# A change to a kernel

A Trainium2 kernel in Tile. Each change is traced through the code before it is run; then its result is given, and at the end why.

## The reference

~~~python
import jax, jax.numpy as jnp
from jax import lax
import numpy as np
D_MODEL = 1024
BATCH = 1
SEQ = 1024
DEPTH = 1
GRID_W = 64
N_ATT_HEADS = 8
ATT_HEAD_DIM = 64
D_ATT = N_ATT_HEADS * ATT_HEAD_DIM
WIN_H_MAX = 8
WIN_W = 16
Q_BLOCK_W = 16
KV_BLOCK_W = Q_BLOCK_W + WIN_W
N_COL_BLOCKS = GRID_W // Q_BLOCK_W
D_REC = D_MODEL
N_REC_BLOCKS = 16
REC_BLOCK = D_REC // N_REC_BLOCKS
CONV_W = 4
LRU_C = 8.0
N_DIR = 2
D_FF = 4 * D_MODEL
EPS = 1e-6
D_IN = 3 * D_ATT + 2 * D_REC + 2 * D_MODEL
SPLITS = [int(v) for v in np.cumsum([D_ATT, D_ATT, D_ATT, D_REC, D_REC, D_MODEL])]
kernel_name = "hybrid_natten_rglru_gated_encoder"
def rms_norm(x, g):
    x32 = x.astype(jnp.float32)
    y = x32 * lax.rsqrt(jnp.mean(x32 * x32, axis=-1, keepdims=True) + EPS)
    return (y * g.astype(jnp.float32)).astype(x.dtype)
def neighbourhood_attention(q, k, v, rpb):
    b, s, h, dh = q.shape
    rows = s // GRID_W
    kh = min(WIN_H_MAX, rows)
    r = np.arange(rows)
    row_start = np.clip(r - kh // 2, 0, rows - kh)
    row_idx = row_start[:, None] + np.arange(kh)[None, :]
    n = np.arange(N_COL_BLOCKS)
    col_start = np.clip(n * Q_BLOCK_W - WIN_W // 2, 0, GRID_W - KV_BLOCK_W)
    col_idx = col_start[:, None] + np.arange(KV_BLOCK_W)[None, :]
    qc = n[:, None] * Q_BLOCK_W + np.arange(Q_BLOCK_W)[None, :]
    win_start = np.clip(qc - WIN_W // 2, 0, GRID_W - WIN_W)
    kc = col_idx[:, None, :]
    valid = (kc >= win_start[..., None]) & (kc < win_start[..., None] + WIN_W)
    d_row = row_idx - r[:, None] + (WIN_H_MAX - 1)
    d_col = np.clip(kc - qc[..., None], -(WIN_W - 1), WIN_W - 1) + (WIN_W - 1)
    scale = ATT_HEAD_DIM ** -0.5
    q_blk = (q * scale).reshape(b, rows, N_COL_BLOCKS, Q_BLOCK_W, h, dh).transpose(0, 4, 1, 2, 3, 5)
    k_grid = k.reshape(b, rows, GRID_W, h, dh).transpose(0, 3, 1, 2, 4)
    v_grid = v.reshape(b, rows, GRID_W, h, dh).transpose(0, 3, 1, 2, 4)
    ri = row_idx[:, None, :, None]
    ci = col_idx[None, :, None, :]
    kg = k_grid[:, :, ri, ci]
    vg = v_grid[:, :, ri, ci]
    scores = jnp.einsum('bhrnqd,bhrnikd->bhrnqik', q_blk, kg).astype(jnp.float32)
    bias = rpb.astype(jnp.float32)[:, d_row[:, None, None, :, None], d_col[None, :, :, None, :]]
    scores = scores + bias[None]
    scores = jnp.where(valid[:, :, None, :], scores, -1e30)
    probs = jax.nn.softmax(scores, axis=(-2, -1)).astype(v.dtype)
    out = jnp.einsum('bhrnqik,bhrnikd->bhrnqd', probs, vg)
    return out.transpose(0, 2, 3, 4, 1, 5).reshape(b, s, h * dh)
def centred_depthwise_conv(u, w, bias):
    s = u.shape[1]
    left = CONV_W // 2
    right = CONV_W - 1 - left
    up = jnp.pad(u, ((0, 0), (left, right), (0, 0)))
    out = bias
    for j in range(CONV_W):
        out = out + up[:, j:j + s] * w[j]
    return out
def block_diag_linear(u, w, b):
    bsz, s, c = u.shape
    ub = u.reshape(bsz, s, N_REC_BLOCKS, REC_BLOCK)
    return jnp.einsum('bsnc,ncd->bsnd', ub, w).reshape(bsz, s, c) + b
def rg_lru(u, w_a, b_a, w_i, b_i, lam, reverse):
    r_gate = jax.nn.sigmoid(block_diag_linear(u, w_a, b_a)).astype(jnp.float32)
    i_gate = jax.nn.sigmoid(block_diag_linear(u, w_i, b_i))
    log_a = -LRU_C * r_gate * jax.nn.softplus(-lam.astype(jnp.float32))
    a = jnp.exp(log_a)
    mult = jnp.sqrt(jnp.maximum(-jnp.expm1(2.0 * log_a), 0.0))
    bx = mult * (i_gate * u).astype(jnp.float32)
    def combine(c1, c2):
        a1, b1 = c1
        a2, b2 = c2
        return a1 * a2, a2 * b1 + b2
    _, h = lax.associative_scan(combine, (a, bx), axis=1, reverse=reverse)
    return h.astype(u.dtype)
def setup_inputs(seed: int = 0) -> dict:
    key = jax.random.key(seed)
    ks = jax.random.split(key, 20)
    f32 = jnp.float32
    nrm = lambda k, shape, fan_in: jax.random.normal(k, shape, f32) * (fan_in ** -0.5)
    x = jax.random.normal(ks[0], (BATCH, SEQ, D_MODEL), f32)
    ln1_g = 1.0 + 0.05 * jax.random.normal(ks[1], (DEPTH, D_MODEL), f32)
    w_in = nrm(ks[2], (DEPTH, D_MODEL, D_IN), D_MODEL)
    b_in = 0.02 * jax.random.normal(ks[3], (DEPTH, D_IN), f32)
    rpb = 0.02 * jax.random.normal(ks[4], (DEPTH, N_ATT_HEADS, 2 * WIN_H_MAX - 1, 2 * WIN_W - 1), f32)
    w_att_o = nrm(ks[5], (DEPTH, D_ATT, D_MODEL), D_ATT)
    conv_w = nrm(ks[6], (DEPTH, CONV_W, D_REC), CONV_W)
    conv_b = 0.02 * jax.random.normal(ks[7], (DEPTH, D_REC), f32)
    w_rg_a = nrm(ks[8], (DEPTH, N_DIR, N_REC_BLOCKS, REC_BLOCK, REC_BLOCK), REC_BLOCK)
    b_rg_a = 0.02 * jax.random.normal(ks[9], (DEPTH, N_DIR, D_REC), f32)
    w_rg_i = nrm(ks[10], (DEPTH, N_DIR, N_REC_BLOCKS, REC_BLOCK, REC_BLOCK), REC_BLOCK)
    b_rg_i = 0.02 * jax.random.normal(ks[11], (DEPTH, N_DIR, D_REC), f32)
    a_c = jax.random.uniform(ks[12], (DEPTH, N_DIR, D_REC), f32, 0.9, 0.999)
    a0 = a_c ** (1.0 / LRU_C)
    lru_lambda = jnp.log(a0) - jnp.log1p(-a0)
    w_rec_o = nrm(ks[13], (DEPTH, D_REC, D_MODEL), D_REC)
    w_out = nrm(ks[14], (DEPTH, D_MODEL, D_MODEL), D_MODEL)
    ln2_g = 1.0 + 0.05 * jax.random.normal(ks[15], (DEPTH, D_MODEL), f32)
    w_ff1 = nrm(ks[16], (DEPTH, D_MODEL, D_FF), D_MODEL)
    w_ff2 = nrm(ks[17], (DEPTH, D_FF, D_MODEL), D_FF)
    lnf_g = 1.0 + 0.05 * jax.random.normal(ks[18], (D_MODEL,), f32)
    return {"x": x, "ln1_g": ln1_g, "w_in": w_in, "b_in": b_in, "rpb": rpb,
            "w_att_o": w_att_o, "conv_w": conv_w, "conv_b": conv_b,
            "w_rg_a": w_rg_a, "b_rg_a": b_rg_a, "w_rg_i": w_rg_i, "b_rg_i": b_rg_i,
            "lru_lambda": lru_lambda, "w_rec_o": w_rec_o, "w_out": w_out,
            "ln2_g": ln2_g, "w_ff1": w_ff1, "w_ff2": w_ff2, "lnf_g": lnf_g}
def reference(x, ln1_g, w_in, b_in, rpb, w_att_o, conv_w, conv_b, w_rg_a, b_rg_a,
              w_rg_i, b_rg_i, lru_lambda, w_rec_o, w_out, ln2_g, w_ff1, w_ff2, lnf_g):
    b, s, _ = x.shape
    for l in range(DEPTH):
        h = rms_norm(x, ln1_g[l])
        z = h @ w_in[l] + b_in[l]
        q, k, v, u, y_branch, g_att, g_rec = jnp.split(z, SPLITS, axis=-1)
        q = q.reshape(b, s, N_ATT_HEADS, ATT_HEAD_DIM)
        k = k.reshape(b, s, N_ATT_HEADS, ATT_HEAD_DIM)
        v = v.reshape(b, s, N_ATT_HEADS, ATT_HEAD_DIM)
        y_att = neighbourhood_attention(q, k, v, rpb[l]) @ w_att_o[l]
        u = centred_depthwise_conv(u, conv_w[l], conv_b[l])
        h_fwd = rg_lru(u, w_rg_a[l, 0], b_rg_a[l, 0], w_rg_i[l, 0], b_rg_i[l, 0], lru_lambda[l, 0], False)
        h_bwd = rg_lru(u, w_rg_a[l, 1], b_rg_a[l, 1], w_rg_i[l, 1], b_rg_i[l, 1], lru_lambda[l, 1], True)
        y_rec = ((h_fwd + h_bwd) * jax.nn.gelu(y_branch)) @ w_rec_o[l]
        mixed = jax.nn.sigmoid(g_att) * y_att + jax.nn.sigmoid(g_rec) * y_rec
        x = x + mixed @ w_out[l]
        h2 = rms_norm(x, ln2_g[l])
        x = x + jnp.square(jax.nn.relu(h2 @ w_ff1[l])) @ w_ff2[l]
    return rms_norm(x, lnf_g)
_drawn_inputs = setup_inputs
def setup_inputs(seed=0):
    import zlib
    import numpy as np
    out = dict(_drawn_inputs(seed))
    spreads = {}
    factors = {'rpb': 37.053, 'b_rg_a': 34.065, 'b_rg_i': 25.203}
    for name, (base, spread) in spreads.items():
        noise = np.random.default_rng([zlib.crc32(name.encode()), seed]).standard_normal(out[name].shape)
        drawn = base * np.exp(spread * noise) if base else spread * noise
        out[name] = __import__('jax').numpy.asarray(drawn.astype(out[name].dtype))
    for name, factor in factors.items():
        out[name] = (out[name] * factor).astype(out[name].dtype)
    return out
~~~

## The kernel

This version passes the check below. Parts that the changes do not touch are left out, as marked.

~~~python
import numpy as np
import concourse.bass as bass
from concourse import mybir
F32 = mybir.dt.float32
F32R = mybir.dt.float32r
AF = mybir.ActivationFunctionType
ALU = mybir.AluOpType
AX = mybir.AxisListType
P = 128
S = 1024
D = 1024
KD = 8
# ... lines 13 to 17 left out
NSLOT = 51
NW = 9
# ... lines 20 to 27 left out
COL_START = [0, 8, 24, 32]
BASE = [0, 4]
class VT:
    def __init__(self, name, shape, dt, tag):
        self.name, self.shape, self.dt, self.tag = name, tuple(shape), dt, tag
        self.writes, self.reads, self.ops, self.acc = [], [], set(), []
        self.real = None
        self.slot = None
    def view(self):
        return VA(self, (), tuple((0, n) for n in self.shape), tuple(range(len(self.shape))))
    def __getitem__(self, key):
        return self.view()[key]
    def rearrange(self, *a, **k):
        return self.view().rearrange(*a, **k)
class VA:
    def __init__(self, base, chain, box, dims):
        self.base, self.chain, self.box, self.dims = base, chain, box, dims
    def __getitem__(self, key):
# ... lines 46 to 48 left out
        if dims is not None:
            box, nd = list(box), []
            for i, d in enumerate(dims):
                k = key[i] if i < len(key) else slice(None)
                lo, hi = box[d]
                if isinstance(k, int):
                    box[d] = (lo + k, lo + k + 1)
                else:
                    if k.step is None or k.step == 1:
                        a, b, _ = k.indices(hi - lo)
                        box[d] = (lo + a, lo + b)
                    nd.append(d)
            box, dims = tuple(box), tuple(nd)
        return VA(self.base, self.chain + (("i", key),), box, dims)
    def rearrange(self, pat, **kw):
        return VA(self.base, self.chain + (("r", pat, kw),), self.box, None)
    def real(self):
        v = self.base.real
# ... lines 67 to 69 left out
    def free(self):
        n = 1
        for lo, hi in self.box[1:]:
            n *= hi - lo
# ... lines 74 to 76 left out
SETS = {"Sigmoid": ("sig",), "Tanh": ("sig", "exp", "gelu"), "Exp": ("exp",), "Sqrt": ("sqrt",),
        "Gelu_apprx_tanh": ("gelu",)}
class Op:
    __slots__ = ("eng", "meth", "args", "kw", "pos", "idx", "preds", "npred", "succ", "cost", "alloc", "sets",
                 "start", "end", "ready", "tiles", "bytes", "why", "sim")
class Plan:
    def __init__(self, slots):
# ... lines 84 to 86 left out
        self.late, self.rlate, self.gated = 1e9, 2, False
    def engine(self, name):
        return _Eng(self, name)
    def add(self, eng, meth, args, kw):
        op = Op()
        op.eng, op.meth, op.pos, op.idx = eng, meth, self.pos - self.boost, len(self.ops)
        args = [a.view() if isinstance(a, VT) else a for a in args]
        kw = {k: (a.view() if isinstance(a, VT) else a) for k, a in kw.items()}
        op.args, op.kw = args, kw
        out = kw.get("out", args[0] if args else None)
        wr = [v for v in (out, kw.get("accum_out")) if isinstance(v, VA)]
        rd = [v for v in list(args) + list(kw.values()) if isinstance(v, VA) and all(v is not w for w in wr)]
        op.preds, op.alloc, op.succ = {}, [], []
        op.why = ""
        for v in rd + wr:
            if v.base.tag in ("pm", "pa"):
                for o in v.base.acc:
                    if o.eng != eng:
                        op.preds[o.idx] = 1
                v.base.acc.append(op)
        for v in rd:
            for o, b in v.base.writes:
                if _hit(b, v.box):
                    op.preds[o.idx] = 1
            v.base.reads.append((op, v.box))
            v.base.ops.add(op.idx)
        for v in wr:
            t = v.base
            if not t.ops:
                op.alloc.append(t)
                t.first = op.idx
                if t.tag == "t":
                    self.talloc.append(op.idx)
                elif t.tag not in "scd":
                    if t.tag in self.last_alloc:
                        op.preds.setdefault(self.last_alloc[t.tag], 0)
                    self.last_alloc[t.tag] = op.idx
            for o, b in t.writes:
                if _hit(b, v.box):
                    op.preds[o.idx] = 1
            for o, b in t.reads:
                if o is not op and _hit(b, v.box):
                    op.preds[o.idx] = 1
            t.writes = [(o, b) for o, b in t.writes if not all(x[0] >= y[0] and x[1] <= y[1]
                                                              for x, y in zip(b, v.box))]
            t.writes.append((op, v.box))
            t.ops.add(op.idx)
        op.preds.pop(op.idx, None)
        if eng == "pe":
# ... lines 136 to 142 stand in the diff
        op.sets = None
        n = wr[0].free() if wr else 0
        psum = any(v.base.tag in ("pm", "pa") for v in rd)
        aps = sum(1 for k in ("scale", "bias") if isinstance(kw.get(k), VA))
        if eng == "pe":
            f32 = isinstance(args[1], VA) and args[1].base.dt == F32
            op.cost = (n * 0.84 if meth == "transpose" else (52 if wr[0].box[0][0] else n * 1.68) if f32 else n * 0.417) + 2.6
        elif eng == "act":
            op.cost = n / 1.2 + (50 if psum else 94) + (93 if aps else 0) + (93 if "accum_out" in kw else 0)
            fn = args[2].name if hasattr(args[2], "name") else str(args[2]).split(".")[-1]
            op.sets = SETS.get(fn)
            if op.sets:
                if self.last_tab is not None:
                    op.preds.setdefault(self.last_tab, 0)
                self.last_tab = op.idx
        elif eng == "dve":
            two = meth in ("tensor_copy", "tensor_scalar") and not psum
            aps = sum(1 for a in args[2:] if isinstance(a, VA) and a.free() == 1)
# ... lines 161 to 163 left out
        elif eng == "pool":
# ... lines 165 to 168 left out
        if meth == "dma_start":
            v = (wr + rd)[0]
# ... lines 171 to 174 left out
    def solve(self):
# ... lines 176 to 185 left out
        engs = ("pe", "act", "dve", "pool", "sp")
# ... lines 187 to 192 left out
        dma = [0.0]
# ... lines 194 to 199 left out
        def retry():
            while wait:
# ... lines 202 to 204 left out
                for _, i in todo:
# ... lines 206 to 208 left out
        def admit(op):
            for t in op.alloc:
                if t.slot is None:
# ... lines 212 to 216 left out
                    elif not free[t.tag]:
# ... lines 218 to 235 left out
        while done < len(ops):
# ... lines 237 to 249 left out
            if best is None:
                raise RuntimeError("no order: slots exhausted " + str([(k, v.pos, v.eng, v.meth) for k, v in parked.items()]) + str([(ops[i].pos, ops[i].eng, ops[i].meth, [t.name for t in ops[i].alloc]) for _, i in wait][:8]) + str(sorted({(t.name, left[id(t)]) for o in ops for t in o.tiles if t.tag == "t" and t.slot is not None and left[id(t)] > 0})) + str(ops[self.talloc[tnext[0]]].pos))
# ... lines 252 to 306 left out
def emit(tc, x, prm, wst, wv, wg, watt, wrec, wout, wff1, wff2, tb, bv, lnf, out):
    nc = tc.nc
    from contextlib import ExitStack
    plan = Plan({"t": NSLOT - NW, "w": NW, "s": 48, "pm": 2, "pa": 4, "c": 64, "d": 72})
    pe, act, dve, pool, sp = [plan.engine(e) for e in ("pe", "act", "dve", "pool", "sp")]
    with ExitStack() as ctx:
        uid = [0]
        def nm(s):
            uid[0] += 1
            return f"{s}_{uid[0]}"
        def T(name, dt=F32, shape=(P, 1024)):
            return VT(nm(name), shape, dt, "t")
        def C(name, shape):
            return VT(nm(name), shape, F32, "c")
        def s1(name):
            return VT(nm(name), (P, 1), F32, "s")
        def Dr(name):
            return VT(nm(name), (P, 1024), F32, "d")
        def PM():
            return VT(nm("pm"), (P, 1024), F32, "pm")
        def PA():
            return VT(nm("pa"), (P, 512), F32, "pa")
# ... lines 329 to 333 left out
        def SD(pos, fn, boost=0.0):
            side.append((pos, len(side), fn, boost))
        class Obj:
            pass
        def split(dst_hi, dst_lo, src):
            act.activation(dst_hi, src, AF.Copy)
            dve.tensor_sub(dst_lo, src, dst_hi)
        def wjob(src, shape, use, lead=(22.0, 9.3, 9.0), on_dve=False, tag="w", stag="w"):
            o = Obj()
            def dma():
                o.st = VT(nm("ws"), shape, F32, stag)
                sp.dma_start(o.st, src)
            def hi():
                o.hi = VT(nm("wh"), shape, F32R, tag)
                if on_dve:
                    dve.tensor_copy(o.hi, o.st)
                else:
                    act.activation(o.hi, o.st, AF.Copy)
            def lo():
                o.lo = VT(nm("wl"), shape, F32R, tag)
                dve.tensor_sub(o.lo, o.st, o.hi)
            SD(use - lead[0], dma)
            SD(use - lead[1], hi, 8.0)
            SD(use - lead[2], lo, 8.0)
            return o
# ... lines 359 to 361 left out
        epst = C("epst", [P, 1])
# ... lines 363 to 374 left out
        def softplus():
            lam = pr[:, PC["lam"]:PC["lam"] + 16]
            t0 = C("sp0", [P, 16])
# ... lines 378 to 397 left out
        def rstd_chain(ss, s):
            a = s1("na")
            r = s1("nr")
            u = s1("nu")
            dve.tensor_scalar(a, ss, 1.0 / D, EPS, ALU.mult, ALU.add)
            dve.reciprocal(r, s)
            dve.tensor_scalar(u, r, r, a, ALU.mult, ALU.mult)
            dve.tensor_scalar(u, u, -0.5, 1.5, ALU.mult, ALU.add)
            dve.tensor_mul(r, r, u)
            return r
# ... lines 408 to 436 left out
        def ob_put(dst, src, c0, u):
            cs = slice(u * P, (u + 1) * P)
# ... lines 439 to 454 left out
        def put_D(F, t, ob):
            a, b = F[t], F[t - 4]
            lo, hi = slice(0, 4), slice(4, 8)
# ... lines 458 to 464 left out
        def pjob(o, srcs, p0, p1):
            def dma(j):
                st = VT(nm("ws"), (P, 8, P), F32, "w")
                setattr(o, "w%d" % j, st)
                sp.dma_start(st, srcs[j])
# ... lines 470 to 484 left out
            def sp_(src, nh, nl):
                h, l = T("sh", F32R, (P, 8, P)), T("sl", F32R, (P, 8, P))
                setattr(o, nh, h)
                setattr(o, nl, l)
                split(h, l, getattr(o, src))
# ... lines 490 to 508 left out
        def prod(o, a, ob, b, bank, ev, boost=5.0):
            h = Obj()
            for kk in range(2):
                def run(kk=kk):
                    if kk == 0:
                        h.ps = VT(nm("pm"), (P, 512), F32, "pm") if bank else PA()
                    hi, lo = o.lhs[a]()
                    for k in (2 * kk, 2 * kk + 1):
                        bh, bl = ob[b]["h"][kk][:, k % 2, :], ob[b]["l"][kk][:, k % 2, :]
                        pe.matmul(h.ps, hi[:, k, :], bh, start=(k == 0), stop=False)
                        pe.matmul(h.ps, hi[:, k, :], bl, start=False, stop=False)
                        pe.matmul(h.ps, lo[:, k, :], bh, start=False, stop=(k == 3))
                last = M(run)
            SD(last + 0.1, lambda: ev(o, h.ps), boost)
        lft, rgt = slice(0, 512), slice(512, 1024)
# ... lines 524 to 545 left out
        def pairs(srcs, stores, ob, pre):
            ps_ = []
            for st in stores:
                o = Obj()
                o.r0, o.store = None, st
                ps_.append(o)
            st = here()
            for i in range(pre):
                pjob(ps_[i], srcs[i], st + 4 * i, st + 4 * pre + 10 * i)
            for i0 in range(0, pre, 2):
                g = ps_[i0:min(i0 + 2, pre)]
                for o in g:
                    prod(o, "A11", ob, "B11", 1, ev1, 30.0)
                for o in g:
                    prod(o, "A12", ob, "B21", 1, ev2, 30.0)
            for i, o in enumerate(ps_):
                if i >= pre:
                    pjob(o, srcs[i], here(), here() + 2)
                    prod(o, "A11", ob, "B11", 1, ev1, 10.0)
                prod(o, "S2", ob, "T2", 0, ev6)
                if i >= pre:
                    prod(o, "A12", ob, "B21", 1, ev2)
                prod(o, "S3", ob, "T3", 0, ev7)
                prod(o, "A22", ob, "T4", 0, ev4)
                prod(o, "S1", ob, "T1", 0, ev5)
                prod(o, "S4", ob, "B22", 0, ev3)
        def here():
            return len(main)
# ... lines 574 to 593 left out
        for i in range(4):
            o = Obj()
            wvj.append(o)
            def dma(i=i, o=o):
                o.st = T("ws", F32, (P, 2, 512))
                sp.dma_start(o.st, wv[i])
            def sp_(i=i, o=o):
                o.hi = T("wh", F32R, (P, 2, 512))
                o.lo = T("wl", F32R, (P, 2, 512))
                if i in WD:
                    dve.tensor_copy(o.hi, o.st)
                else:
                    act.activation(o.hi, o.st, AF.Copy)
                dve.tensor_sub(o.lo, o.st, o.hi)
# ... lines 608 to 616 left out
        def put_0(t):
            F1[t] = T("F", F32, (P, 8, P))
            cs = slice(t * P, (t + 1) * P)
            for b in range(2):
                pt = PA()
                ks = range(4 * b, 4 * b + 4)
# ... lines 623 to 655 left out
        for t in range(8):
            def vq(t=t, o=Obj()):
                def run(q):
                    if q == 0:
                        o.ps = PM()
                    ps = o.ps[:, :512]
                    w = wvj[q]
                    for p, wp in (("h", "hi"), ("h", "lo"), ("l", "hi")):
                        for k in (2 * q, 2 * q + 1):
                            pe.matmul(ps, hT.at(p, k, t * P, P), getattr(w, wp)[:, k % 2, :],
                                      start=(k == 0 and p + wp == "hhi"), stop=(k == 7 and p == "l"))
                    if q == 3:
                        if t % 2 == 0:
                            vsb[t // 2] = T("v", F32, (P, 2, 512))
                        dve.tensor_add(vsb[t // 2][:, t % 2, :], ps, bvb)
                        if t % 2 == 0:
                            vd[t // 2] = VT(nm("vd"), (4, P, 512), F32, "d")
                        for n in range(4):
                            for rr in range(2):
                                p0 = rr * 64 + COL_START[n]
                                r0 = (2 * (t % 2) + rr) * 32
                                sp.dma_start(vd[t // 2][n, r0:r0 + 32, :], vsb[t // 2][p0:p0 + 32, t % 2, :])
# ... lines 678 to 698 left out
        def tprod(w, objs, kk=KD, wsel=None):
            o = Obj()
            for k in range(kk):
                def run(k=k):
                    if k == 0:
                        o.ps = PM()
                    wh = w.hi if wsel is None else w.hi[:, wsel]
                    wl = w.lo if wsel is None else w.lo[:, wsel]
                    for b in range(2):
                        c = slice(b * 512, (b + 1) * 512)
                        pe.matmul(o.ps[:, c], wh[:, k, :], objs.at("h", k, b * 512, 512), start=(k == 0), stop=False)
                    for b in range(2):
                        c = slice(b * 512, (b + 1) * 512)
                        pe.matmul(o.ps[:, c], wh[:, k, :], objs.at("l", k, b * 512, 512), start=False, stop=False)
                    for b in range(2):
                        c = slice(b * 512, (b + 1) * 512)
                        pe.matmul(o.ps[:, c], wl[:, k, :], objs.at("h", k, b * 512, 512), start=False, stop=(k == kk - 1))
                o.last = M(run)
            return o
        qs, kh, kl = [None] * 4, [None] * 4, [None] * 4
# ... lines 719 to 766 left out
        tiles = []
# ... lines 768 to 803 left out
        def a_av(o):
# ... lines 805 to 813 left out
            if o.n == 3:
# ... lines 815 to 819 left out
                if o.hd == 1 and o.hf == 1:
                    attd[o.m] = Dr("attd")
                    sp.dma_start(attd[o.m], att[o.m])
        nt = len(tiles)
        for s in range(nt):
            o = tiles[s]
            if o.n == 0:
# ... lines 827 to 829 left out
                else:
                    SD(tiles[s - 8].pos + 3.6, lambda h=h, hf=o.hf: b_load(h, hf))
            SD(o.pos, lambda o=o: a_qk(o))
            nxt = [tiles[s + d].pos if s + d < nt else tiles[-1].pos + (s + d - nt + 1) for d in range(4)]
            SD(nxt[1] + 0.1, lambda o=o: a_norm(o))
            SD(nxt[2] + 0.2, lambda o=o: a_tr(o))
            SD(nxt[3] + 0.3, lambda o=o: a_av(o))
        rec = [None] * 8
        wgj = [None] * 4
        us, ys = {}, {}
        def utask(j):
            w = wjob(wst[8 + j], (P, 8, P), here(), (20.0, 14.0, 13.7), True)
            us[j] = tprod(w, hT)
        def ytask(j):
            w = wjob(wst[16 + j], (P, 8, P), here(), (20.0, 14.0, 13.7), True)
            ys[j] = o = tprod(w, hT)
            def ev():
                o.y = T("y")
                dve.tensor_scalar(o.y, o.ps, col("by", j), None, ALU.add)
            SD(o.last + 0.1, ev, 30.0)
        for j in range(8):
            if j == 0:
                utask(0)
            U = us[j].last - 7
# ... lines 854 to 857 left out
            if j % 2 == 0:
                wgj[j // 2] = wjob(wg[j // 2], (P, 2, 4, P), U + 11, (22.0, 6.3, 6.0), True)
            R = Obj()
            base = U + 7.1
            def at(us, fn, base=base):
                SD(base + us / 1.6, fn)
            def uev(R=R, ou=ou, j=j):
                R.u = T("u")
                act.activation(R.u, ou.ps, AF.Identity, bias=col("bu", j), scale=1.0)
            def conv(R=R, j=j):
                R.uc = T("uc")
                u = R.u
                dve.tensor_scalar(R.uc, u, col("cw", 16 + j), col("cb", j), ALU.mult, ALU.add)
                for jj, sh in ((0, -2), (1, -1), (3, 1)):
                    if sh < 0:
                        d_, s_ = slice(-sh, S), slice(0, S + sh)
                    else:
                        d_, s_ = slice(0, S - sh), slice(sh, S)
                    dve.scalar_tensor_tensor(R.uc[:, d_], u[:, s_], col("cw", jj * 8 + j), R.uc[:, d_],
                                             ALU.mult, ALU.add)
            def ucs(R=R):
                R.hi = T("uh", F32R)
                R.lo = T("ul", F32R)
                dve.tensor_copy(R.hi, R.uc)
                dve.tensor_sub(R.lo, R.uc, R.hi)
            R.g = {}
            def gate_pe(ty, d, R=R, j=j):
                w = wgj[j // 2]
                wh = w.hi[:, j % 2, ty * 2 + d, :]
                wl = w.lo[:, j % 2, ty * 2 + d, :]
                pss = R.g[ty, d] = [PA(), PA()]
                for b in range(2):
                    pe.matmul(pss[b], wh, R.hi[:, b * 512:(b + 1) * 512], start=True, stop=False)
                for b in range(2):
                    pe.matmul(pss[b], wh, R.lo[:, b * 512:(b + 1) * 512], start=False, stop=False)
                for b in range(2):
                    pe.matmul(pss[b], wl, R.hi[:, b * 512:(b + 1) * 512], start=False, stop=True)
            def gate_act(ty, d, R=R, j=j):
                pss = R.g[ty, d]
                g = R.g[ty, d] = T("g")
                for b in range(2):
                    act.activation(g[:, b * 512:(b + 1) * 512], pss[b], AF.Sigmoid,
                                   bias=col("ba" if ty == 0 else "bi", d * 8 + j), scale=1.0)
            def tanh(d, R=R, j=j):
# ... lines 902 to 908 stand in the diff
                R.sq[d] = T("sq")
                act.activation(R.sq[d], R.g[0, d], AF.Square)
            def m2(d, R=R):
                dve.scalar_tensor_tensor(R.th[d], R.sq[d], 1.0, R.th[d], ALU.add, ALU.mult)
            def sqrt(d, R=R):
                act.activation(R.th[d], R.th[d], AF.Sqrt)
            def gelu(R=R, oy=oy, j=j):
                R.ge = oy.y
                act.activation(R.ge, oy.y, AF.Gelu_apprx_tanh)
            def scan(d, R=R):
                bx = R.g[1, d]
                dve.tensor_mul(bx, bx, R.th[d])
                st = slice(None) if d == 0 else slice(None, None, -1)
# ... lines 922 to 928 stand in the diff
            SD(base, uev, 30.0)
            at(1.0, conv)
            at(5.0, ucs)
            for gi, (ty, d) in enumerate(((0, 0), (1, 0), (0, 1), (1, 1))):
                at(7.5 + 2.5 * gi, lambda ty=ty, d=d, f=gate_pe: f(ty, d))
                at(9.3 + 2.5 * gi, lambda ty=ty, d=d, f=gate_act: f(ty, d))
            at(13.0, lambda f=iu: f(0))
            at(17.8, lambda f=iu: f(1))
            at(17.9, lambda f=tanh: f(0))
            at(18.0, lambda f=tanh: f(1))
            at(20.0, lambda f=exp: f(0))
            at(20.1, lambda f=exp: f(1))
            at(22.5, lambda f=sq: f(0))
            at(22.6, lambda f=sq: f(1))
            SD(max(base + 26.0 / 1.6, oy.last + 0.6), gelu)
# ... lines 944 to 950 left out
            SD(max(base + 36 / 1.6, oy.last + 1.5), rmul)
        RE = here()
        aT = [Obj() for _ in range(4)]
        def att_load(k):
            att[k] = T("att")
            sp.dma_start(att[k], attd[k])
        def att_split(k):
            aT[k].hi = T("ah", F32R)
            aT[k].lo = T("al", F32R)
            plan.gated = True
            split(aT[k].hi, aT[k].lo, att[k])
            plan.gated = False
        mt, sg = [None] * 8, [None] * 8
        def g_load(lst, c):
            lst[c % 8] = T("g")
            sp.dma_start(lst[c % 8], gd[c])
        for j in range(8):
            if j == 0:
                for k in range(4):
                    SD(here() - 20 + 2 * k, lambda k=k: att_load(k))
                    SD(here() - 11 + 2 * k, lambda k=k: att_split(k))
            if j % 2 == 0:
                wa = wjob(watt[j // 2], (P, 2, 4, P), here(), (22.0, 10.3, 10.0), True)
            SD(here() - 6, lambda j=j: g_load(mt, j))
# ... lines 975 to 977 left out
            SD(o.last + 0.1, evya, 30.0)
        RO = here()
        rT = [Obj() for _ in range(8)]
        def rec_split(k):
            rT[k].hi = T("rh", F32R)
            rT[k].lo = T("rl", F32R)
            plan.gated = True
            split(rT[k].hi, rT[k].lo, rec[k])
            plan.gated = False
# ... lines 987 to 991 left out
        for j in range(8):
            w = wjob(wrec[j], (P, 8, P), here())
            SD(here() - 6, lambda j=j: g_load(sg, 8 + j))
            o = tprod(w, Full(rT))
            def evyr(o=o, j=j):
                dve.tensor_mul(sg[j], o.ps, sg[j])
                dve.tensor_add(mt[j], sg[j], mt[j])
                for b in range(2):
                    split(mx.at("h", j, b * 512, 512), mx.at("l", j, b * 512, 512), mt[j][:, b * 512:(b + 1) * 512])
            SD(o.last + 0.1, evyr, 30.0)
        x1 = [None] * 8
        x1d = [None] * 8
        WO = here()
        wo = [[None] * 4 for _ in range(2)]
        for c in range(2):
            for q in range(4):
                if c == 0:
                    wo[c][q] = wjob(wout[c, q], (P, 2, 512), WO, (16.0 - 2 * q, 8.3 - 2 * q, 8.0 - 2 * q))
                else:
                    wo[c][q] = wjob(wout[c, q], (P, 2, 512), WO + 16, (16.0 - 2 * q, 12.3 - 2 * q, 12.0 - 2 * q),
                                    tag="t", stag="t")
        def load_x1(t):
            x1[t] = T("x1")
            sp.dma_start(x1[t], x[t * P:(t + 1) * P, :])
        def wo_run(c, t, ks, o):
            if ks[0] == 0:
                o.ps = PA()
            for k in ks:
                lh = mx.at("h", k, t * P, P)
                ll = mx.at("l", k, t * P, P)
                w = wo[c][k // 2]
                pe.matmul(o.ps, lh, w.hi[:, k % 2, :], start=(k == 0), stop=False)
                pe.matmul(o.ps, lh, w.lo[:, k % 2, :], start=False, stop=False)
                pe.matmul(o.ps, ll, w.hi[:, k % 2, :], start=False, stop=(k == 7))
        def wo_ev(c, t, o):
            cs = slice(c * 512, (c + 1) * 512)
            dve.tensor_add(x1[t][:, cs], o.ps, x1[t][:, cs])
        def norm2_a(t, o):
            o.ss = s1("ss")
            o.h = T("h2")
            act.activation(o.h, x1[t], AF.Square, accum_out=o.ss)
            o.s = s1("ns")
            act.activation(o.s, o.ss, AF.Sqrt, bias=epst, scale=1.0 / D)
        def norm2_b(t, o):
            r = rstd_chain(o.ss, o.s)
            dve.tensor_scalar(o.h, x1[t], r, None, ALU.mult)
            x1d[t] = Dr("x1d")
            sp.dma_start(x1d[t], x1[t])
        F2_ = [None] * 8
        ob2 = {}
        def ob_alloc(names):
            for n in names:
                ob2[n] = ob_new(n)
        def put_O(t):
            a, b, u = F2_[t], F2_[t - 4], t - 4
            ob_put(ob2["T2"], a, 4, u)
            ob_put(ob2["T1"], b, 0, u)
            ob_put(ob2["T3"], a, 0, u)
            ob_put(ob2["T4"], b, 4, u)
# ... lines 1051 to 1053 left out
        def ln2(t, i):
            oo = Obj()
# ... lines 1056 to 1059 left out
            if t == 0:
                SD(i + LT + 0.05, lambda: ob_alloc(("B11", "B21")))
            if t < 4:
                SD(i + LT + 0.1, lambda: (ob_put(ob2["B11"], F2_[t], 0, t), ob_put(ob2["B21"], F2_[t], 4, t)))
                return
            if t == 4:
                SD(i + LT + 0.05, lambda: ob_alloc(("B22",)))
                SD(WO + 64, lambda: ob_alloc(("T2", "T1", "T3", "T4")))
            SD(i + LT + 0.1, lambda: put_D(F2_, t, ob2), bo)
            SD(max(i + LT + 0.2, WO + 64.1), lambda: put_O(t), LO)
        LT, LB, LO = 4.8, 25.0, 0.0
        for tg in range(2):
            ts_ = range(tg * 4, tg * 4 + 4)
            os_ = {(c, t): Obj() for t in ts_ for c in range(2)}
            if tg == 0:
                for t in ts_:
                    for ks in ((0, 1), (2, 3), (4, 5)):
                        M(lambda t=t, ks=ks, o=os_[0, t]: wo_run(0, t, ks, o))
                for t in ts_:
                    i = M(lambda t=t, o=os_[0, t]: wo_run(0, t, (6, 7), o))
                    SD(i + 0.1, lambda t=t, o=os_[0, t]: wo_ev(0, t, o))
                order = [(1, t) for t in ts_]
            else:
                order = [(c, t) for t in ts_ for c in range(2)]
            for c, t in order:
                for ks in ((0, 1), (2, 3), (4, 5), (6, 7)):
                    i = M(lambda c=c, t=t, ks=ks, o=os_[c, t]: wo_run(c, t, ks, o))
# ... lines 1087 to 1169 stand in the diff
            plan.pos, plan.boost = p, boost
            fn()
        plan.late = WO
        plan.total = plan.solve()
        pools = {}
        for tag, n in plan.slots.items():
            if tag == "c":
                pools[tag] = ctx.enter_context(tc.tile_pool(name="cp", bufs=1))
            elif tag == "d":
                pools[tag] = ctx.enter_context(tc.tile_pool(name="dp", bufs=1, space=bass.MemoryType.DRAM))
            elif tag in ("pm", "pa"):
                pools[tag] = ctx.enter_context(tc.tile_pool(name=tag, bufs=1, space=bass.MemoryType.PSUM))
            else:
                pools[tag] = ctx.enter_context(tc.tile_pool(name=tag + "p", bufs=1))
        ctx.enter_context(tc.manual_schedule())
        def make(t):
            return pools[t.tag].tile(list(t.shape), t.dt, tag=f"{t.tag}{t.slot}", name=t.name)
        plan.issue(nc, make)
def pack(inp):
# ... lines 1189 to 1198 left out
    def stat(w):
        k, m = w.shape[0] // P, w.shape[1] // P
# ... lines 1201 to 1204 left out
    for ty, nme in enumerate(("w_rg_a", "w_rg_i")):
# ... lines 1206 to 1215 left out
    wff1 = f(stat(inp["w_ff1"][0]))
    wff2 = f(inp["w_ff2"][0])
    rpb = inp["rpb"][0]
    tb = np.full((8, 2, 2, 8, 16, 2, 12, 32), NEG, np.float32)
    for r in range(16):
# ... lines 1221 to 1223 left out
        for n in range(4):
            for c in range(16):
                qc = 16 * n + c
                ws = min(max(qc - 8, 0), 48)
                k0 = ws - COL_START[n]
                e0 = ws - qc + 15
                tb[:, hf, n // 2, r8, c, n % 2, i0:i0 + 8, k0:k0 + 16] = rpb[:, d0:d0 + 8, e0:e0 + 16]
    tb = f(tb.reshape(8, 2, 2, P, 2, 384))
    return {"x": f(inp["x"][0]), "prm": prm, "wst": wst, "wv": wv, "wg": wg, "watt": watt, "wrec": wrec,
            "wout": wout, "wff1": wff1, "wff2": wff2, "tb": tb, "bv": f(b_in[1024:1536]), "lnf": f(inp["lnf_g"])}
def kernel(**inputs):
# ... lines 1235 to 1241 left out
    for name, a in arrs.items():
        arrays[f"in_{name}_dram"] = a
        args.append(nc.dram_tensor(f"in_{name}_dram", a.shape, mybir.dt.from_np(a.dtype), kind="ExternalInput").ap())
    args.append(nc.dram_tensor("out_0_dram", (S, D), F32, kind="ExternalOutput").ap())
# ... lines 1246 to 1249 left out
~~~

## The check

Each version is built for the chip and then run in the instruction-level simulator with its race detector on. The run must end, and the outputs must be finite and agree with the reference within bounds. A version can fail by a data race, a semaphore race, a deadlock, NaN or inf, wrong values, a read of memory that it has not written, or a refusal by the build. The simulator fills memory that was never written with NaN and refuses most reads of bytes that still belong to an earlier tile. Tile gives a tile its slot at its first write; tiles of one tag take their slots in the order in which the code first writes them, while other ready work may be reordered; a deadlock over slots is found when the kernel is built.

## Change 1, to the kernel above

~~~diff
--- before.py
+++ after.py
@@ -136,7 +136,7 @@
             self.mark = op.idx
         elif (eng == "sp" or meth == "memset" or self.gated) and self.mark is not None:
             op.preds.setdefault(self.mark, 0)
-        op.tiles = {v.base for v in rd + wr}
+        op.tiles = list(dict.fromkeys(v.base for v in rd + wr))
         for t in op.tiles:
             if t.first != op.idx:
                 op.preds.setdefault(t.first, 0)
@@ -902,7 +902,7 @@
                 R.th[d] = T("th")
                 act.activation(R.th[d], R.g[0, d], AF.Tanh, scale=spp[:, d * 8 + j:d * 8 + j + 1])
             def iu(d, R=R):
-                pool.tensor_tensor(R.g[1, d], R.g[1, d], R.uc, ALU.mult)
+                dve.tensor_tensor(R.g[1, d], R.g[1, d], R.uc, ALU.mult)
             def exp(d, R=R, j=j):
                 act.activation(R.g[0, d], R.g[0, d], AF.Exp, scale=spn[:, d * 8 + j:d * 8 + j + 1])
             def sq(d, R=R):
@@ -922,7 +922,7 @@
                 dve.tensor_tensor_scan(bx[:, st], R.g[0, d][:, st], bx[:, st], 0.0, ALU.mult, ALU.add)
             def hsum(R=R, j=j):
                 rec[j] = R.g[1, 0]
-                pool.tensor_tensor(rec[j], R.g[1, 0], R.g[1, 1], ALU.add)
+                dve.tensor_tensor(rec[j], R.g[1, 0], R.g[1, 1], ALU.add)
             def rmul(R=R, j=j):
                 dve.tensor_mul(rec[j], rec[j], R.ge)
             R.th, R.sq = {}, {}
@@ -1087,83 +1087,195 @@
                 SD(i + 0.1, lambda c=c, t=t, o=os_[c, t]: wo_ev(c, t, o), 30.0)
                 if c == 1:
                     ln2(t, i)
-        rd = [None] * 32
+        ra, rb, r12, r34 = [[None] * 8 for _ in range(4)]
         def ff_store(i):
+            q, par = i // 2, i % 2
+            o = Obj()
+            def keep(lst, shape, src):
+                if par == 0:
+                    lst[q] = VT(nm("rd"), shape, F32, "d")
+                sp.dma_start(lst[q][:, :, par, :] if len(shape) == 4 else lst[q][:, par, :], src)
             def store(r, half):
-                c = 2 * i + half
                 act.activation(r, r, AF.Relu)
                 act.activation(r, r, AF.Square)
-                rd[c] = Dr("rd")
-                sp.dma_start(rd[c], r)
+                if half == 1:
+                    o.r1 = r
+                    keep(rb, (P, 2, 2, 512), r.rearrange("p (a b) -> p a b", a=2))
+                    return
+                keep(ra, (P, 2, 512), r[:, lft])
+                a, b = T("ra", F32, (P, 2, 512)), T("rb", F32, (P, 2, 512))
+                dve.tensor_add(a[:, 0], r[:, rgt], o.r1[:, rgt])
+                dve.tensor_sub(a[:, 1], a[:, 0], r[:, lft])
+                keep(r12, (P, 2, 2, 512), a)
+                dve.tensor_sub(b[:, 0], r[:, lft], r[:, rgt])
+                dve.tensor_sub(b[:, 1], o.r1[:, lft], a[:, 1])
+                keep(r34, (P, 2, 2, 512), b)
             return store
-        pairs([(wff1[2 * i], wff1[2 * i + 1]) for i in range(16)], [ff_store(i) for i in range(16)], ob2, 4)
-        rr = [Obj() for _ in range(32)]
-        w2 = [None] * 32
+        def hid(i):
+            return 4 * (i // 2) + i % 2
+        pairs([(wff1[hid(i)], wff1[hid(i) + 2]) for i in range(16)], [ff_store(i) for i in range(16)], ob2, 4)
+        acc = {p: [None, None] for p in range(1, 8)}
+        def A(p, tt):
+            return acc[p][tt // 2][:, tt % 2, :]
+        def acc_load(p, t0, cs):
+            for h in range(2):
+                acc[p][h] = T("acc", F32, (P, 2, 512))
+                for e in range(2):
+                    sp.dma_start(acc[p][h][:, e, :], x1d[t0 + 2 * h + e][:, cs])
+        F2 = here()
+        SD(F2 - 2, lambda: acc_load(2, 0, lft))
+        SD(F2 + 6, lambda: acc_load(3, 0, rgt))
+        SD(F2 + 14, lambda: acc_load(7, 4, rgt))
+        SD(F2 + 18, lambda: acc_load(4, 4, lft))
+        def acc_sub():
+            for h in range(2):
+                dve.tensor_sub(acc[4][h], acc[4][h], acc[7][h])
+        SD(F2 + 29, acc_sub)
+        RS = {1: lambda q: ra[q], 2: lambda q: rb[q][:, 0], 4: lambda q: rb[q][:, 1], 5: lambda q: r12[q][:, 0],
+              6: lambda q: r12[q][:, 1], 7: lambda q: r34[q][:, 0], 3: lambda q: r34[q][:, 1]}
+        WB = {1: "B11", 2: "B21", 3: "B22", 4: "T4", 5: "T1", 6: "T2", 7: "T3"}
         fin = Obj()
-        F2 = here()
-        x2 = [None] * 8
-        def reload(t):
-            x2[t] = T("x2")
-            sp.dma_start(x2[t], x1d[t])
-        for t in range(8):
-            SD(F2 - 4 + t, lambda t=t: reload(t))
-        def rjob(k, use, lead):
-            o = rr[k]
-            def dma():
-                o.st = VT(nm("rs"), (P, 1024), F32, "w")
-                sp.dma_start(o.st, rd[k])
-            def sp_():
-                o.hi, o.lo = T("fh", F32R), T("fl", F32R)
-                split(o.hi, o.lo, o.st)
-            SD(use - lead - 8, dma)
-            SD(use - lead, sp_, 8.0)
-        def ff2(ks, last):
+        def final(t, lh, rh, i):
+            o = Obj()
+            def sq(half):
+                if half == 0:
+                    o.h = T("fo")
+                    o.ss = [s1("ss"), s1("ss")]
+                act.activation(o.h[:, (lft, rgt)[half]], (lh, rh)[half](), AF.Square, accum_out=o.ss[half])
+            def root():
+                o.s, o.sum = s1("ns"), s1("ss")
+                dve.tensor_add(o.sum, o.ss[0], o.ss[1])
+                act.activation(o.s, o.sum, AF.Sqrt, bias=epst, scale=1.0 / D)
+                r = rstd_chain(o.sum, o.s)
+                for half in range(2):
+                    cs = (lft, rgt)[half]
+                    dve.scalar_tensor_tensor(o.h[:, cs], (lh, rh)[half](), r, fin.g[:, cs], ALU.mult, ALU.mult)
+                    sp.dma_start(out[t * P:(t + 1) * P, cs], o.h[:, cs])
+            return sq, root
+        def ff2(qs, first, last):
             st = here()
-            nk = len(ks)
-            for q, k in enumerate(ks):
-                ld = (nk - q) * 3.0
-                w2[k] = wjob(wff2[k * P:(k + 1) * P, :], (P, 1024), st, (ld + 9.5, ld + 1.5, ld + 1.2), tag="t")
-                rjob(k, st, ld)
-            for t in range(8):
-                for c in range(2):
-                    def run(t=t, c=c):
-                        ps = PA()
-                        cs = slice(c * 512, (c + 1) * 512)
-                        for q in range(nk):
-                            k = ks[q]
-                            lh = rr[k].hi[:, t * P:(t + 1) * P]
-                            ll = rr[k].lo[:, t * P:(t + 1) * P]
-                            pe.matmul(ps, lh, w2[k].hi[:, cs], start=(q == 0), stop=False)
-                            pe.matmul(ps, lh, w2[k].lo[:, cs], start=False, stop=False)
-                            pe.matmul(ps, ll, w2[k].hi[:, cs], start=False, stop=(q == nk - 1))
-                        dve.tensor_add(x2[t][:, cs], ps, x2[t][:, cs])
+            W = {q: {} for q in qs}
+            nq = len(qs)
+            X = {}
+            order = [1, 6, 7, 5, 4] if last else [1, 2, 3, 5, 7, 6, 4]
+            def wload(q, b):
+                k0, cs = (4 * q if b in ("B11", "B12") else 4 * q + 2), (lft if b in ("B11", "B21") else rgt)
+                W[q][b] = T("w2", F32, (P, 2, 512))
+                sp.dma_start(W[q][b], wff2[k0 * P:(k0 + 2) * P, cs].rearrange("(k p) n -> p k n", p=P))
+            def comb(q, n):
+                w = W[q]
+                if n == "T1":
+                    w[n] = w["B11"]
+                    dve.tensor_sub(w[n], w["B12"], w["B11"])
+                elif n == "T3":
+                    w[n] = w["B12"]
+                    dve.tensor_sub(w[n], w["B22"], w["B12"])
+                elif n == "T2":
+                    w[n] = T("w2", F32, (P, 2, 512)) if last else w["B22"]
+                    dve.tensor_sub(w[n], w["B22"], w["T1"])
+                else:
+                    w[n] = w["T2"] if last else w["B21"]
+                    dve.tensor_sub(w[n], w["B21"], w["T2"])
+            def gate(fn):
+                def run():
+                    plan.gated = True
+                    fn()
+                    plan.gated = False
+                return run
+            def rload(p, q):
+                X[p, q] = o = Obj()
+                o.st = VT(nm("rs"), (P, 2, 512), F32, "w")
+                sp.dma_start(o.st, RS[p](q))
+            def rsplit(p, q):
+                o = X[p, q]
+                o.rh, o.rl = T("rh", F32R, (P, 2, 512)), T("rl", F32R, (P, 2, 512))
+                split(o.rh, o.rl, o.st)
+            def wsplit(p, q):
+                o = X[p, q]
+                o.wh, o.wl = T("wh", F32R, (P, 2, 512)), T("wl", F32R, (P, 2, 512))
+                split(o.wh, o.wl, W[q][WB[p]])
+            for pi, p in enumerate(order + ([2, 3] if last else [])):
+                for qi, q in enumerate(qs):
+                    use = st + 4 * nq * pi - 4 * (nq - 1 - qi)
+                    SD(use - RL, lambda p=p, q=q: rload(p, q))
+                    SD(use - WL, gate(lambda p=p, q=q: wsplit(p, q)))
+                    SD(use - WL + 0.6, gate(lambda p=p, q=q: rsplit(p, q)))
+                    nxt = {1: "T1", 3: "T2", 2: None, 5: None, 7: None, 6: "T4", 4: None}[p]
+                    if last:
+                        nxt = {1: "T2", 6: "T4"}.get(p)
+                    if p == 1:
+                        for e, b in enumerate(("B11", "B12", "B21", "B22")):
+                            SD(use - WLD + 1.5 * e, lambda q=q, b=b: wload(q, b))
+                        SD(use - WL + 0.3, gate(lambda q=q: comb(q, "T1")))
+                        SD(use - WL + 2.3, gate(lambda q=q: comb(q, "T3")))
+                        if last:
+                            SD(use - WL + 2.5, gate(lambda q=q: comb(q, "T2")))
+                    if p == (6 if last else 3):
+                        if not last:
+                            SD(use - WL + 0.3, gate(lambda q=q: comb(q, "T2")))
+                            SD(use - WL + 3.3, gate(lambda q=q: comb(q, "T4")))
+                        else:
+                            SD(use - WL + 0.3, gate(lambda q=q: comb(q, "T4")))
+            def tile(p, tt, ev):
+                h = Obj()
+                for qi, q in enumerate(qs):
+                    def run(qi=qi, q=q):
+                        if qi == 0:
+                            h.ps = PA()
+                        o = X[p, q]
+                        ts = slice(tt * P, (tt + 1) * P)
+                        for c in range(2):
+                            f, l = qi == 0 and c == 0, qi == nq - 1 and c == 1
+                            pe.matmul(h.ps, o.rh[:, c, ts], o.wh[:, c, :], start=f, stop=False)
+                            pe.matmul(h.ps, o.rh[:, c, ts], o.wl[:, c, :], start=False, stop=False)
+                            pe.matmul(h.ps, o.rl[:, c, ts], o.wh[:, c, :], start=False, stop=l)
                     i = M(run)
-                if last:
-                    o = Obj()
-                    def final_a(t=t, o=o):
-                        o.ss = s1("ss")
-                        o.h = T("fo")
-                        act.activation(o.h, x2[t], AF.Square, accum_out=o.ss)
-                        o.s = s1("ns")
-                        act.activation(o.s, o.ss, AF.Sqrt, bias=epst, scale=1.0 / D)
-                    def final_b(t=t, o=o):
-                        r = rstd_chain(o.ss, o.s)
-                        for c in range(2):
-                            cs = slice(c * 512, (c + 1) * 512)
-                            dve.scalar_tensor_tensor(o.h[:, cs], x2[t][:, cs], r, fin.g[:, cs], ALU.mult, ALU.mult)
-                            sp.dma_start(out[t * P:(t + 1) * P, cs], o.h[:, cs])
-                    SD(i + 0.2, final_a)
-                    SD(i + 0.6, final_b)
+                SD(i + 0.1, lambda: ev(p, tt, h.ps), 5.0)
+                return i
+            def ev(p, tt, ps):
+                if first and p in (1, 5, 6):
+                    if tt % 2 == 0:
+                        acc[p][tt // 2] = T("acc", F32, (P, 2, 512))
+                    act.activation(A(p, tt), ps, AF.Copy)
+                    return
+                dve.tensor_add(A(p, tt), ps, A(p, tt))
+            def add(p, q, tt):
+                dve.tensor_add(A(p, tt), A(p, tt), A(q, tt))
+            for p in order:
+                for tt in range(4):
+                    i = tile(p, tt, ev)
+                    if last:
+                        if p == 1:
+                            SD(i + 10, lambda tt=tt: add(2, 1, tt))
+                        if p == 6:
+                            SD(i + 0.2, lambda tt=tt: add(6, 1, tt))
+                        if p == 7:
+                            SD(i + 0.2, lambda tt=tt: add(7, 6, tt))
+                        if p == 5:
+                            SD(i + 0.2, lambda tt=tt: (add(6, 5, tt), add(5, 7, tt)))
+                            SD(i + 4, lambda tt=tt: add(3, 6, tt))
+                        if p == 4:
+                            sq, root = final(4 + tt, lambda tt=tt: A(4, tt), lambda tt=tt: A(5, tt), i)
+                            SD(i + 0.2, lambda tt=tt: add(4, 7, tt))
+                            SD(i + 0.3, lambda f=sq: (f(0), f(1)))
+                            SD(i + 1.5, root)
+            if last:
+                for tt in range(4):
+                    sq, root = final(tt, lambda tt=tt: A(2, tt), lambda tt=tt: A(3, tt), i)
+                    i = tile(2, tt, ev)
+                    SD(i + 0.2, lambda f=sq: f(0), 5.0)
+                    i = tile(3, tt, ev)
+                    SD(i + 0.2, lambda f=sq: f(1), 5.0)
+                    SD(i + 0.6, root, 5.0)
         def load_lnf():
             fin.g = T("lnf")
             sp.dma_start(fin.g, lnf.unsqueeze(0).broadcast_to((P, D)))
-        k0 = 0
-        GR = [2] * 14 + [4]
-        for gi, n in enumerate(GR):
+        RL, WL, WLD = 18, 9, 22
+        GR = [[0, 1], [2, 3], [4, 5], [6, 7]]
+        for gi, cps in enumerate(GR):
             if gi == len(GR) - 1:
-                SD(here() - 8, load_lnf)
-            ff2(list(range(k0, k0 + n)), gi == len(GR) - 1)
-            k0 += n
+                SD(here() + 16, load_lnf)
+            ff2(cps, gi == 0, gi == len(GR) - 1)
         items = [(float(i), -1, fn, 0.0) for i, fn in enumerate(main)] + side
         items.sort(key=lambda z: (z[0], z[1]))
         for p, _, fn, boost in items:
~~~

### Trace

Step 1. Hunks in order.
- `op.tiles` becomes an ordered, de-duplicated list of bases.
- `iu`: the product `R.g[1, d] * R.uc` moves from `pool` to `dve`.
- `hsum`: the sum into `rec[j]` moves likewise.
- FF1 stores: `ff_store` writes DRAM tiles `ra`, `rb`, `r12`, `r34` (tag "d") and takes two new "t" tiles `a`, `b`. `hid(i)` changes the pairing of hidden chunks.
- FF2: a seven-product scheme over eight quads `q`, in groups of two. It uses `acc[1..7]` (14 "t" tiles), weights `W[q]` combined in place, stages in "w", splits in "t" and banks from `PA`.
- `final` squares and scales by halves; `load_lnf` moves to `here() + 16`.

Step 2. Ordered list. The only printed consumers, `for t in op.tiles` and the membership loop in the error text, accept a list. `VT` defines no `__eq__`, so it hashes by identity. Closed.

Step 3. Moved elementwise ops. Is `tensor_tensor` legal on `dve` with these operands? All are SBUF tiles of 128 partitions starting at partition 0. The Trainium skill's hang rule for VectorE concerns two SBUF inputs that start in different quadrants, and these start in the same one. The output equals an input exactly, and two-input ops have no two-port mode. In `hsum` the plan records the reads of both scans and the write. The next DVE access, `rmul`, reads `rec[j]` through a recorded write.

Step 4. Does `store` see `o.r1` before half 0 uses it? The `ev` bodies are left out. The issue order in `pairs` is A11, S2, A12, S3, A22, S1, S4, and for prefetched pairs A11 and A12 come first. In this scheme the second row is complete after A22 and S1, while the first row needs S4 (`ev3`), the last. Half 1 therefore comes first, as `o.r1 = r` needs. The exact calls to `store` are not printed.

Step 5. Layout by hand.
- i=0: `hid`=0, sources 0 and 2, q=0, par=0.
- i=1: `hid`=1, sources 1 and 3, par=1.
- i=7: `hid`=4*3+1=13, sources 13 and 15, q=3.
- i=15: `hid`=29, sources 29 and 31, q=7.

All 32 chunks occur once. Half 0 holds chunks 4q+par, half 1 holds 4q+2+par. `wload` takes `k0 = 4*q` or `4*q+2`, and `"(k p) n -> p k n"` puts chunk k0+k at index k, so `rh[:, c, ts]` meets `wh[:, c, :]` on the same hidden chunk.

In `keep`, `lst[q][:, :, par, :]` has shape (P,2,512), as do `a`, `b` and the rearranged `r`. For `ra`, `lst[q][:, par, :]` is (P,512), like `r[:, lft]`. Par 0 allocates and writes half, par 1 the rest. All of `ra[q]` is written before `rload`: the first `rload` stands at F2-4-18 = F2-22 for q=0, whose pairs 0 and 1 come near the start of FF1.

Step 6. Algebra of the left operand. `a[:,0]` = A21+A22 = S1, `a[:,1]` = S1-A11 = S2, `b[:,0]` = A11-A21 = S3, `b[:,1]` = A12-S2 = S4. `RS` maps 5→S1, 6→S2, 7→S3, 3→S4, 1→A11, 2→A12, 4→A22. `WB` pairs them with T1, T2, T3, B22, B11, B21, T4. These are the products the scheme needs.

Step 7. In-place weights: does any overwrite come before its last reader? Ordinary group, offsets from q's first use U:
- U-9 `wsplit` of B11; U-8.7 T1 over B11; U-6.7 T3 over B12, after T1 has read B12.
- U-1 split of B21.
- U+7 split of B22; U+7.3 T2 over B22; U+10.3 T4 = B21-T2 over B21.
- U+15 T1, U+23 T3, U+31 T2, U+39 T4.

Every overwrite follows its reader in recorded order, so `t.reads` supplies the predecessor.

Last group, order 1,6,7,5,4,2,3: T2 goes to a new tile at U-6.5, is split at U-1, and T4 overwrites it at U-0.7. B21 and B22 stay intact for p=2 and 3. Closed by `w[n] = T("w2", F32, (P, 2, 512)) if last else w["B22"]`.

Step 8. In the last group products 2 and 3 alternate, so does p=3 start before its splits? Tile (3,0) starts at st+42. Its splits for q1 stand at st+48-9 = st+39 and st+39.6, before it.

Step 9. Accumulators. x1 is loaded into acc 2, 3, 7 and 4 from `x1d` at F2-2, +6, +14, +18. First additions come at about F2+9, +17, +33, +49. `acc_sub` at F2+29 reads acc7 before F2+33 and makes acc4 = x_left - x_right. Products 1, 5 and 6 start by `AF.Copy` when `first`.

At the end: 6+=1 gives U2; 7+=6 gives U3 with x_right; 6+=5 gives U4; 5+=7 gives C22 with x; 3+=6 gives C12; 4+=7 cancels x_right and gives C21, because the code's T4 is B21-T2 and is added. 2+=1 gives C11. Each addition follows its `ev` (i+0.1 before i+0.2). In `p == 5`, `add(6, 5)` comes after p=7 has used acc6.

Step 10. PSUM. Each `h.ps` is one 2 KiB bank: `start` only at qi=0, c=0, `stop` only at qi=1, c=1, the other group's bank being its own tile. The Trainium skill says `first_mm` clears bits over the bank's written quadrants; no second open group shares the bank. Another engine's read is ordered by `v.base.acc`.

Step 11. `final`: `sq(0)` allocates `o.h` and both sums before `sq(1)`; `root` adds the two and writes each half of `o.h` before that half's DMA out. `fin.g` is loaded at st+16, and the first `root` falls near st+35.

Step 12. Can slots run out? "t" has 51-9 = 42. In steady FF2, at the last split of p=4 there are live 14 acc, 8 next weights, 4 splits of q0, one T4 and 4 new: 31. The tight place is before F2: seven operands in `ob2`, apparently four tiles each (28), plus 8 weight tiles from F2-26 and the last pair's operands. B11's, T2's and later tiles free one by one as the last pair runs, and the estimate reaches about 42. `admit`, `pjob` and the order of "t" are left out, so this neither proves nor rules out "slots exhausted". "w" needs about four stages of nine. The FF1 results in "d" are 32 tiles, as before.

Step 13. Weighing. Indices, algebra, overwrites and banks all hold. The riskiest new access is the in-place T4 over T2 in the last group, closed by the split at U-1 standing before U-0.7 with the read recorded. The remaining risk is a slot deadlock at the FF1 to FF2 seam, which no printed line shows. The forecast is a pass, with deadlock at build as the alternative.

Verdict before the run: it passes the check (chance of passing: 78 in 100).

### Result

The version passed the check.

## Why change 1 passed

A near version gave wrong values:

~~~text
output 0 (1, 1024, 1024): relative error 1.651e-01 (under 2e-2 is asked for); farthest at (0, 592, 13): 2.6912319660186768 for 0.5512680411338806
~~~

From that version to this one:

~~~diff
--- before.py
+++ after.py
@@ -1126,10 +1126,10 @@
         SD(F2 - 2, lambda: acc_load(2, 0, lft))
         SD(F2 + 6, lambda: acc_load(3, 0, rgt))
-        SD(F2 + 22, lambda: acc_load(7, 4, rgt))
-        SD(F2 + 30, lambda: acc_load(4, 4, lft))
+        SD(F2 + 14, lambda: acc_load(7, 4, rgt))
+        SD(F2 + 18, lambda: acc_load(4, 4, lft))
         def acc_sub():
             for h in range(2):
                 dve.tensor_sub(acc[4][h], acc[4][h], acc[7][h])
-        SD(F2 + 36, acc_sub)
+        SD(F2 + 29, acc_sub)
         RS = {1: lambda q: ra[q], 2: lambda q: rb[q][:, 0], 4: lambda q: rb[q][:, 1], 5: lambda q: r12[q][:, 0],
               6: lambda q: r12[q][:, 1], 7: lambda q: r34[q][:, 0], 3: lambda q: r34[q][:, 1]}
~~~

The version holds because `acc_sub` reads `acc[7]` while it still contains only the loaded x. In the first group, product 7 is fifth of seven, at 8 positions each, so it starts at F2+32. Its `ev` calls stand at F2+33.1, 35.1, 37.1 and 39.1, each adding to `acc[7]`. `SD(F2 + 29, acc_sub)` precedes them all and follows both loads, at F2+14 and F2+18. `items.sort` fixes that order in the recorded dependences. So `acc[4]` is x_left minus x_right, and the final `add(4, 7, tt)` cancels x_right, up to fp32 rounding.

The near version had `SD(F2 + 36, acc_sub)`. Two additions, tt 0 and 1, came first, both into `acc[7][0]`. The subtraction then also removed the first group's product 7 from `acc[4][0]`, and `add(4, 7, tt)` merely gave it back: that share was missing from C21 for rows 512 to 767, left half. The message's farthest point, row 592, column 13, lies there. Every access was ordered, so no race was reported, only wrong values.

The rule comes from the code: dependences follow the order in which positions are replayed, and an in-place accumulator means different things before and after its first product.

On a chip. No chip run of this version is shown, and a pass in the simulator leaves that open.

The trace in hindsight. The forecast was right. Step 9 decided it: "`acc_sub` at F2+29 reads acc7 before F2+33", with the cancellation of x_right worked out. Recounted, the first additions for products 2, 3, 7 and 4 are at F2+9.1, 17.1, 33.1 and 49.1, as stated. Steps 7 and 8 also recount correctly, splits at st+39 against a start at st+42 included. One count is short: step 12's 31 at the last split of p=4 (st+39) leaves out the eight split tiles of product 6, whose splits stand at st+27 to st+31.6 and whose matmuls start only at st+40. That makes 39 of 42, which still fits. Step 4 (half 1 stored first) rested on left-out `ev` bodies, and step 12 on `admit` and a rough slot estimate; the pass settles both for this build. Step 13 named the T4 overwrite as riskiest; the near version broke at `acc_sub` instead, which step 9 had already closed.

To carry over. When a one-time correction reads an accumulator that later products update in place, compute the replay position of the correction and of the first update, and check that it falls after both loads and before that update.
